# A change to a kernel

A Trainium2 kernel in raw Bass. Each change is traced through the code before it is run; then its result is given, and at the end why.

## The inputs

From the reference program:

~~~python
D_MODEL = 1024
BATCH = 1
SEQ = 256
DEPTH = 2
N_A_LAYERS = (DEPTH + 1) // 2
N_B_LAYERS = DEPTH // 2
N_DENSE = (DEPTH + 1) // 2
N_MOE = DEPTH // 2
MLA_HEADS = 8
QK_NOPE = 128
QK_ROPE = 64
V_HEAD = 128
Q_LORA = 384
KV_LORA = 256
ROPE_THETA = 10000.0
Q_BLOCK = 128
SWA_HEADS = 16
SWA_KV_HEADS = 2
SWA_HEAD_DIM = 64
WINDOW = 128
BLOCK = 128
REL_BUCKETS = 32
REL_MAX_DIST = 128
D_FF = 2816
N_EXPERTS = 8
TOP_K = 2
D_FF_EXPERT = 3584
EPS = 1e-6
NEG_INF = -1e30
kernel_name = "yoco_mla_swa_sink_t5_moe_trunk"
_drawn_inputs = setup_inputs
def setup_inputs(seed: int = 0) -> dict:
    key = jax.random.key(seed)
    ks = iter(jax.random.split(key, 40))
    f32 = jnp.float32
    def w(shape, fan_in):
        return jax.random.normal(next(ks), shape, f32) * (fan_in ** -0.5)
    def gain(shape):
        return 1.0 + 0.1 * jax.random.normal(next(ks), shape, f32)
    def small(shape, s=0.02):
        return s * jax.random.normal(next(ks), shape, f32)
    x = jax.random.normal(next(ks), (BATCH, SEQ, D_MODEL), f32)
    offset = jax.random.randint(next(ks), (BATCH, 1), 0, 1024, dtype=jnp.int32)
    positions = (offset + jnp.arange(SEQ, dtype=jnp.int32)[None, :]).astype(jnp.int32)
    kvw = SWA_KV_HEADS * SWA_HEAD_DIM
    return {
        "x": x,
        "positions": positions,
        "mla_w_in": w((N_A_LAYERS, D_MODEL, Q_LORA + KV_LORA + QK_ROPE), D_MODEL),
        "mla_g_q": gain((N_A_LAYERS, Q_LORA)),
        "mla_g_kv": gain((N_A_LAYERS, KV_LORA)),
        "mla_w_uq": w((N_A_LAYERS, Q_LORA, MLA_HEADS * (QK_NOPE + QK_ROPE)), Q_LORA),
        "mla_w_ukv": w((N_A_LAYERS, KV_LORA, MLA_HEADS * (QK_NOPE + V_HEAD)), KV_LORA),
        "mla_w_o": w((N_A_LAYERS, MLA_HEADS * V_HEAD, D_MODEL), MLA_HEADS * V_HEAD),
        "kv_g": gain((D_MODEL,)),
        "kv_w": w((D_MODEL, 2 * kvw), D_MODEL),
        "kv_b": small((2 * kvw,)),
        "swa_w_q": w((N_B_LAYERS, D_MODEL, SWA_HEADS * SWA_HEAD_DIM), D_MODEL),
        "swa_b_q": small((N_B_LAYERS, SWA_HEADS * SWA_HEAD_DIM)),
        "swa_sinks": small((N_B_LAYERS, SWA_HEADS), 0.5),
        "swa_w_o": w((N_B_LAYERS, SWA_HEADS * SWA_HEAD_DIM, D_MODEL), SWA_HEADS * SWA_HEAD_DIM),
        "swa_b_o": small((N_B_LAYERS, D_MODEL)),
        "rel_bias": small((REL_BUCKETS, SWA_HEADS), 0.5),
        "g_attn": gain((DEPTH, D_MODEL)),
        "g_ffn": gain((DEPTH, D_MODEL)),
        "ffn_w_gate": w((N_DENSE, D_MODEL, D_FF), D_MODEL),
        "ffn_w_up": w((N_DENSE, D_MODEL, D_FF), D_MODEL),
        "ffn_w_down": w((N_DENSE, D_FF, D_MODEL), D_FF),
        "moe_w_router": w((N_MOE, D_MODEL, N_EXPERTS), D_MODEL),
        "moe_w_gate": w((N_MOE, N_EXPERTS, D_MODEL, D_FF_EXPERT), D_MODEL),
        "moe_w_up": w((N_MOE, N_EXPERTS, D_MODEL, D_FF_EXPERT), D_MODEL),
        "moe_w_down": w((N_MOE, N_EXPERTS, D_FF_EXPERT, D_MODEL), D_FF_EXPERT),
        "g_final": gain((D_MODEL,)),
    }
def setup_inputs(seed=0):
    import zlib
    import numpy as np
    out = dict(_drawn_inputs(seed))
    spreads = {}
    factors = {'swa_b_q': 5.837, 'swa_sinks': 7.107}
    for name, (base, spread) in spreads.items():
        noise = np.random.default_rng([zlib.crc32(name.encode()), seed]).standard_normal(out[name].shape)
        drawn = base * np.exp(spread * noise) if base else spread * noise
        out[name] = __import__('jax').numpy.asarray(drawn.astype(out[name].dtype))
    for name, factor in factors.items():
        out[name] = (out[name] * factor).astype(out[name].dtype)
    return out
~~~

## The kernel

This version passes the check below. Parts that the changes do not touch are left out, as marked.

~~~python
from contextlib import ExitStack
import numpy as np
import concourse.bass as bass
from concourse import mybir
ALU = mybir.AluOpType
ACT = mybir.ActivationFunctionType
AX = mybir.AxisListType
F32 = mybir.dt.float32
F32R = mybir.dt.float32r
BF16 = mybir.dt.bfloat16
I32 = mybir.dt.int32
U32 = mybir.dt.uint32
P = 128
# ... lines 14 to 89 left out
class Semaphores:
    def __init__(self, sem):
# ... lines 92 to 126 left out
        self.sincos_ready = sem("sincos_ready")
        self.latq_mm = sem("latq_mm")
        self.latkv_mm = sem("latkv_mm")
        self.cq_ready = sem("cq_ready")
        self.ckv_ready = sem("ckv_ready")
        self.krope_ready = sem("krope_ready")
        self.cT_mm = sem("cT_mm")
        self.cqT_ready = sem("cqT_ready")
        self.ckvT_ready = sem("ckvT_ready")
        self.krT_ready = sem("krT_ready")
        self.qk_mm = sem("qk_mm")
        self.qk_ready = sem("qk_ready")
        self.qrope_mm = sem("qrope_mm")
        self.qrope_ready = sem("qrope_ready")
        self.ukv_v_mm = sem("ukv_v_mm")
        self.v_ready = sem("v_ready")
        self.qrT_mm = sem("qrT_mm")
        self.qrT_ready = sem("qrT_ready")
        self.score_mm = sem("score_mm")
        self.s_ready = sem("s_ready")
        self.negmax_ready = sem("negmax_ready")
        self.exp_ready = sem("exp_ready")
        self.p_ready = sem("p_ready")
        self.pT_mm = sem("pT_mm")
        self.pT_ready = sem("pT_ready")
        self.pv_mm = sem("pv_mm")
        self.oT_ready = sem("oT_ready")
        self.oT_hi_ready = sem("oT_hi_ready")
        self.oT_lo_ready = sem("oT_lo_ready")
        self.wo_hi_ready = sem("wo_hi_ready")
        self.wo_lo_ready = sem("wo_lo_ready")
        self.wo_mm = sem("wo_mm")
        self.h_attn0 = sem("h_attn0")
        self.fgu_mm = sem("fgu_mm")
        self.fsg_ready = sem("fsg_ready")
        self.fhh_ready = sem("fhh_ready")
        self.ftr_mm = sem("ftr_mm")
        self.fhhT_hi_ready = sem("fhhT_hi_ready")
        self.fhhT_lo_ready = sem("fhhT_lo_ready")
        self.whi_ready = sem("whi_ready")
        self.wlo_ready = sem("wlo_ready")
        self.xg_ready = sem("xg_ready")
        self.xhi_ready = sem("xhi_ready")
        self.fdown_mm = sem("fdown_mm")
        self.fh_added = sem("fh_added")
        self.table_step = sem("table_step")
        self.delta_ready = sem("delta_ready")
        self.onehot_ready = sem("onehot_ready")
        self.bias_mm = sem("bias_mm")
        self.bias_ready = sem("bias_ready")
        self.kT_mm = sem("kT_mm")
        self.kT_ready = sem("kT_ready")
        self.sv_mm = sem("sv_mm")
        self.sv_ready = sem("sv_ready")
        self.sq_mm = sem("sq_mm")
        self.sq_ready = sem("sq_ready")
        self.bo_added = sem("bo_added")
        self.sscore_mm = sem("sscore_mm")
        self.ss_ready = sem("ss_ready")
        self.snegmax_ready = sem("snegmax_ready")
        self.sexp_ready = sem("sexp_ready")
        self.esink_ready = sem("esink_ready")
        self.sp_ready = sem("sp_ready")
        self.spT_mm = sem("spT_mm")
        self.spT_ready = sem("spT_ready")
        self.spv_mm = sem("spv_mm")
        self.soT_ready = sem("soT_ready")
        self.swo_mm = sem("swo_mm")
        self.h_attn1 = sem("h_attn1")
        self.hT_mm = sem("hT_mm")
        self.hT_ready = sem("hT_ready")
        self.router_mm = sem("router_mm")
        self.route_mask = sem("route_mask")
        self.gate_arg = sem("gate_arg")
        self.gate_exp = sem("gate_exp")
        self.route_cum_mm = sem("route_cum_mm")
        self.counts_ready = sem("counts_ready")
        self.order_ready = sem("order_ready")
        self.piece_landed = [sem("piece_landed%d" % n) for n in range(LAPS)]
        self.ahead_loaded_a = sem("ahead_loaded_a")
# ... lines 207 to 212 stand in the diff
        self.up_mm = sem("up_mm")
        self.hh_ready = sem("hh_ready")
        self.hhT_ready = sem("hhT_ready")
        self.down_mm = sem("down_mm")
        self.y_ready_a = sem("y_ready_a")
        self.y_ready_v = sem("y_ready_v")
        self.y_last = sem("y_last")
        self.cleared = sem("cleared")
        self.sel_ready = sem("sel_ready")
        self.gath_mm = sem("gath_mm")
        self.gath_first = sem("gath_first")
        self.xgT_ready_a = sem("xgT_ready_a")
        self.xgT_ready_v = sem("xgT_ready_v")
        self.selg_ready = sem("selg_ready")
        self.sgt_mm = sem("sgt_mm")
        self.sgt_ready = sem("sgt_ready")
        self.scat_mm = sem("scat_mm")
        self.h_added = sem("h_added")
def build(nc, x, positions, w_in, g_q, g_kv, w_uq, w_ukv, w_o, kv_g, kv_w, kv_b, swa_w_q, swa_b_q,
          swa_sinks, swa_w_o, swa_b_o, rel_bias, g_attn, g_ffn, f_gate, f_up, f_down, w_router,
          e_gate, e_up, e_down, g_final, consts, out):
    with ExitStack() as ctx:
        at = {}
        def sb(name, shape, dt=F32):
            t = ctx.enter_context(nc.sbuf_tensor(name, shape, dt))
            at[name] = nc.sbuf_base - 4 * int(np.prod(shape[1:]))
            return t
        def over(name, shape, under, columns, dt=F32R):
            return nc.alloc_sbuf_tensor_at(name, shape, dt, offset=at[under] + 4 * columns)
        ps = ctx.enter_context(nc.psum_tensor("ps", [P, 8, 512], F32))
        s = Semaphores(lambda name: ctx.enter_context(nc.semaphore(name)))
        slot_landed = [s.slot0, s.slot1, s.slot2, s.slot3, s.slot4, s.slot5, s.slot6]
        ring = sb("ring", [P, RING, SLOT])
        h = sb("h", [P, TT, D])
        xn = sb("xn", [P, TT, D])
        xT = sb("xT", [P, KD, S])
        xT2 = sb("xT2", [P, KD, S])
        arena = sb("arena", [P, 12288])
        cst = sb("cst", [P, C_N])
        vecs = sb("vecs", [V_N, P])
        vecT = sb("vecT", [P, V_N])
        pos_i = sb("pos_i", [P, TT], I32)
        pos_f = sb("pos_f", [P, TT])
        stat = sb("stat", [P, 16])
        minus_half = sb("minus_half", [P, TT])
        wr = sb("wr", [P, 2 * KD - 1, NE])
        kvb_row = sb("kvb_row", [1, P])
        sinks_h = sb("sinks_h", [P, AH])
        sinks = sb("sinks", [P, AH])
        n_items = sb("n_items", [P, 2], I32)
        wide = sb("wide", [P, ITEMS_MAX], I32)
        order = sb("order", [P, NE], I32)
        ranks = sb("ranks", [P, 8, NE])
        slots = sb("slots", [P, TT, ITEMS_MAX + 1])
        gates = sb("gates", [P, TT, ITEMS_MAX + 1])
        rt = sb("rt", [P, TT, 72])
        ridx = sb("ridx", [P, TT, 8], U32)
        ident = cst[:, C_ID:C_ID + P]
        def gcol(base, k):
            return vecT[:, base + k:base + k + 1]
        used = [0]
        def carve(n, pattern=None, **dims):
            v = arena[:, used[0]:used[0] + n]
            used[0] += n
            return v.rearrange(pattern, **dims) if pattern else v
        qT = carve(MH * S, "p (k n) -> p k n", k=MH)
        probs = carve(MH * 3 * P, "p (k n) -> p k n", k=MH)
        pT = carve(2 * 3 * P, "p (k n) -> p k n", k=2)
        qrT = carve(4 * S, "p (k n) -> p k n", k=4)
        krT = carve(S)
        MLA_DEAD = used[0]
        cq = carve(TT * QL, "p (t n) -> p t n", t=TT)
        ckv = carve(TT * KVL, "p (t n) -> p t n", t=TT)
        cqT = carve(3 * S, "p (k n) -> p k n", k=3)
        ckvT = carve(2 * S, "p (k n) -> p k n", k=2)
        qr = carve(TT * MH * ROPE, "p (t n) -> p t n", t=TT)
        kr = carve(TT * P, "p (t n) -> p t n", t=TT)
        cosn = carve(TT * 2 * HALF, "p (t n) -> p t n", t=TT)
        ang = carve(6 * TT * HALF, "p (a t n) -> p a t n", a=6, t=TT)
        rtmp = carve(2 * MH * HALF, "p (a n) -> p a n", a=2)
# ... lines 293 to 327 left out
        HT_BANK = (0, 1, 6, 0)
# ... lines 329 to 371 left out
        kvw, swq, swo = rows_of(kv_w), rows_of(swa_w_q[0]), rows_of(swa_w_o[0])
        stream = [
            ("win_q", win[:, :, 0:QL], KD, QL, s.latq_mm, 2),
            ("win_kv", win[:, :, QL:QL + KVL + ROPE], KD, KVL + ROPE, s.latkv_mm, 2),
            ("uq0", wuq[:, :, 0:768], 3, 768, s.qrope_mm, 2),
            ("uq1", wuq[:, :, 768:1536], 3, 768, s.qrope_mm, 4),
            ("ukv", wukv, 2, 2048, s.ukv_v_mm, 4),
            ("wo0", wo[:, :, 0:512], KD, 512, s.wo_mm, 4),
            ("wo1", wo[:, :, 512:1024], KD, 512, s.wo_mm, 4),
        ]
        def f_cols(c):
            return min(FC, DFF - c * FC)
        units = []
        for c in range(FCH):
            nk = SLOT // 2 // f_cols(c)
            for kind in "gu":
                units += [(kind, c, k0, nk, f_cols(c)) for k0 in range(0, KD, nk)]
            if c >= 1:
                units += [("d", c - 1, half, f_cols(c - 1) // P, 512) for half in range(2)]
        units.append(("d", FCH - 1, 0, f_cols(FCH - 1) // P, D))
        NU = len(units)
        def units_of(kind, c):
            return [q for q, u in enumerate(units) if u[0] == kind and u[1] == c]
        downs = [(c, t, half, units_of("d", c)[half]) for c in range(FCH - 1) for half in range(2) for t in range(TT)]
        downs += [(FCH - 1, t, half, NU - 1) for t in range(TT) for half in range(2)]
        def used_up(q):
            if units[q][0] == "d":
                return s.fdown_mm, 1 + max(n for n, d in enumerate(downs) if d[3] == q)
            return s.fgu_mm, sum(1 for u in units[:q + 1] if u[0] != "d")
        rows_T_after = {(0, 0): units_of("g", 1)[0], (0, 1): units_of("g", 1)[1]}
        for c in range(1, FCH - 1):
            rows_T_after[(c, 0)] = units_of("d", c - 1)[1]
            rows_T_after[(c, 1)] = units_of("g", c + 1)[0]
        for t in range(TT):
            rows_T_after[(FCH - 1, t)] = units_of("d", FCH - 2)[0]
        def rows_T_of(q):
            return [ct for ct in rows_T_after if rows_T_after[ct] == q]
        BIAS_UNIT0 = 1
        assert BIAS_UNIT0 + BIAS_ROUNDS <= NU
        def bias_round_of(q):
            return q - BIAS_UNIT0 if 0 <= q - BIAS_UNIT0 < BIAS_ROUNDS else None
        def ffn_piece(kind, c):
            name, n, last = "f%s%d" % (kind, c), f_cols(c), units_of(kind, c)[-1]
            if kind == "d":
                return (name, fd[:, 4 * c:4 * c + n // P, :], n // P, D, s.wlo_ready, last + 1)
            sem, count = (s.fgu_mm, 2) if name == "fg0" else (s.wlo_ready, last + 1)
            return (name, (fg if kind == "g" else fu)[:, :, c * FC:c * FC + n], KD, n, sem, count)
        for c in range(FCH):
            stream += [ffn_piece("g", c), ffn_piece("u", c)]
            if c >= 1:
                stream.append(ffn_piece("d", c - 1))
        stream.append(ffn_piece("d", FCH - 1))
        stream += [
            ("kvw", kvw, KD, 256, s.sv_mm, 2),
            ("wq0", swq[:, 0:4, :], 4, D, s.sq_mm, 4),
            ("wq1", swq[:, 4:8, :], 4, D, s.sq_mm, 4),
            ("swo0", swo[:, :, 0:512], KD, 512, s.swo_mm, 3),
            ("swo1", swo[:, :, 512:1024], KD, 512, s.swo_mm, 4),
        ]
        DENSE = len(stream)
        where = {t[0]: n for n, t in enumerate(stream)}
        slot_of = [5, 6] + [(n - (DENSE - 2)) % 5 for n in range(DENSE - 2)]
        fill_of = [sum(1 for m in range(n + 1) if slot_of[m] == slot_of[n]) for n in range(DENSE)]
        def earlier_fill(n, slot):
            return max([m for m in range(n) if slot_of[m] == slot], default=None)
        def w_of(name):
            n = where[name]
            _, _, k, cols, _, _ = stream[n]
            return ring[:, slot_of[n], 0:k * cols].rearrange("p (k n) -> p k n", k=k)
        def weights_here(eng, name):
            n = where[name]
            eng.wait_ge(slot_landed[slot_of[n]], 16 * fill_of[n])
        def unit_of_weights(q):
            kind, c, k0, nk, cols = units[q]
            w = w_of("f%s%d" % (kind, c))
            w = w[:, :, k0 * cols:(k0 + 1) * cols] if kind == "d" else w[:, k0:k0 + nk, :]
            if q < 2:
                lo = lo_slot[slot_of[where["fg0"]]][:, q * nk * cols:(q + 1) * nk * cols]
                return [w] + [v.rearrange("p (k n) -> p k n", k=nk) for v in (head_hi[:, q, :], lo)]
            return [w] + [v[:, q % 2, 0:nk * cols].rearrange("p (k n) -> p k n", k=nk) for v in (w_hi, w_lo)]
# ... lines 452 to 457 stand in the diff
        whole = ring[:].rearrange("p a n -> p (a n)")
        def turn_of(m, first):
            return sum(1 for p_ in range(m) if p_ not in AHEAD) if first else m - OUTSIDE
        def place(m, first):
            return PIECE * ((FIRST_AT + turn_of(m, first)) % LAPS)
        def landing(m, first):
            return s.piece_landed[turn_of(m, first) % LAPS]
        def dense_under(m):
            return range(place(m, True) // SLOT, (place(m, True) + PIECE - 1) // SLOT + 1)
        def piece_here(eng, i, m, first):
            if first and m in AHEAD_A:
                eng.wait_ge(s.ahead_loaded_a, 16 * len(AHEAD_A))
            elif first and m in AHEAD_B:
                eng.wait_ge(s.ahead_loaded_b, 16)
            elif first and m in AHEAD_C:
                eng.wait_ge(s.ahead_loaded_c, 16)
            else:
                eng.wait_ge(landing(m, first), i * (16 * NP // LAPS) + 16 * (turn_of(m, first) // LAPS + 1))
        def piece(m, first):
            if first and m in AHEAD:
                return AHEAD[m]
            return whole[:, place(m, first):place(m, first) + PIECE]
        def down_row(r):
            c0 = (place(DOWN0, False) + D * r) % (LAPS * PIECE)
            return whole[:, c0:c0 + D]
        def down_pieces(r):
            return range(DOWN0 + D * r // PIECE, DOWN0 + (D * r + D - 1) // PIECE + 1)
        def last_down_row(m):
            return (PIECE * (m + 1 - DOWN0) - 1) // D
        def in_tail(r):
            return D * r + D > PIECE * (NP - DOWN0) - PIECE // 2
        def bank_of(a, j):
            return THIRDS * a + j
        def done_at(a, j, n):
            return THIRDS * a + (j + 1 if j < n - 1 else THIRDS)
        def step_of(a, j, n):
            return done_at(a, j, n) - THIRDS * a - j
        eg = e_gate[0].rearrange("e (k p) f -> p e k f", p=P)
        eu = e_up[0].rearrange("e (k p) f -> p e k f", p=P)
        ed = e_down[0].rearrange("e (a p j) n -> p e a (j n)", a=2, p=P)
        def x_gained(t, b):
            v = (fsg if t == 0 else fhh)[:, b, :]
            return v.rearrange("p (k n) -> p k n", k=4)
        def hidden_T_place(part, c, t):
            j0 = 0 if c < FCH - 1 else 4
            return part[:, j0:j0 + f_cols(c) // P, t * P:(t + 1) * P]
        def hidden_T_rows(part, c):
            j0 = 0 if c < FCH - 1 else 4
            return part[:, j0:j0 + f_cols(c) // P, :]
        def hidden_T_bank(c, t):
            c0 = 0 if c < FCH - 1 else t * f_cols(c)
            return ps[:, 4, c0:c0 + f_cols(c)].rearrange("p (j n) -> p j n", n=P)
        def both_or(c, t):
            return 2 * FCH if c == FCH - 1 else 2 * c + t + 1
        block = ctx.enter_context(nc.Block())
        @block.sync
        def _(sp):
            sp.dma_start(h[:, 0, :], x[0, 0:P, :]).then_inc(s.x_loaded0, 16)
            sp.dma_start(ident, consts[:, C_ID:C_ID + P]).then_inc(s.ident_loaded, 16)
            sp.dma_start(h[:, 1, :], x[0, P:2 * P, :]).then_inc(s.x_loaded1, 16)
            for n, (name, src, k, cols, _, _) in enumerate(stream):
                old = earlier_fill(n, slot_of[n])
                if old is not None:
                    sp.wait_ge(stream[old][4], stream[old][5])
                sp.dma_start(w_of(name), src).then_inc(slot_landed[slot_of[n]], 16)
                if name == "win_q":
                    sp.dma_start(cst[:, C_ID + P:C_N], consts[:, C_ID + P:C_N]).then_inc(s.consts_loaded, 16)
            def piece_of_expert(m, expert):
                kind, half, part = pieces[m]
                if kind == "d":
                    return ed[:, expert, half, part * PIECE:(part + 1) * PIECE]
                return (eg if kind == "g" else eu)[:, expert, part, :]
            def room_for(i, m, first):
                if first and turn_of(m, True) < LAPS:
                    for sl in dense_under(m):
                        if sl >= 5:
                            sp.wait_ge(*used_up(NU - 1))
                        else:
                            sp.wait_ge(*stream[earlier_fill(DENSE, sl)][4:6])
                    return
                if not first and m < LAPS:
                    sp.wait_ge(s.down_mm, i * (2 * TILES) + (last_down_row(m + 2 * LAPS) + 2 - 2 * TILES))
                    return
                under = m - LAPS
                if first:
                    in_ring = [p_ for p_ in range(NP) if p_ not in AHEAD]
                    under = in_ring[in_ring.index(m) - LAPS]
                kind, _, k = pieces[under]
                if k < KD - 1:
                    sp.wait_ge(s.gu_read, i * (2 * KD - 2) + ((KD - 1) * (kind == "u") + k + 1))
                else:
                    sp.wait_ge(s.gate_mm if kind == "g" else s.up_mm, i * (2 * THIRDS) + 2 * THIRDS)
            def load_item(i, expert, first):
                for m in range(NP):
                    if first and m == 5:
                        sp.wait_ge(s.spT_mm, AH)
                        for ma, room in AHEAD_A.items():
                            sp.dma_start(room, piece_of_expert(ma, expert)).then_inc(s.ahead_loaded_a, 16)
                        sp.wait_ge(s.spv_mm, MH)
                        for ma, room in AHEAD_B.items():
                            sp.dma_start(room, piece_of_expert(ma, expert)).then_inc(s.ahead_loaded_b, 16)
                    if first and m == LAPS + 1:
                        sp.wait_ge(s.swo_mm, 4)
                        sp.wait_ge(s.router_mm, 2)
                        for ma, room in AHEAD_C.items():
                            sp.dma_start(room, piece_of_expert(ma, expert)).then_inc(s.ahead_loaded_c, 16)
# ... lines 564 to 570 stand in the diff
                        sp.dma_start(piece(m, first)[:, 0:mid], src[:, 0:mid]).then_inc(landing(m, first), 16)
                        sp.dma_start(piece(m, first)[:, mid:PIECE], src[:, mid:PIECE]).then_inc(s.tail_landed, 16)
            load_item(0, 0, True)
            sp.wait_ge(s.counts_ready, 1)
            sp.wait_ge(s.order_ready, 1)
            with sp.Fori(1, NE) as i:
                load_item(i, sp.value_load(order[0:1, bass.ds(i, 1)], min_val=0, max_val=NE - 1), False)
            items = sp.value_load(n_items[0:1, 0:1], min_val=NE, max_val=ITEMS_MAX)
            for sweep in range(1, SWEEPS):
                with sp.If(items > sweep * NE):
                    with sp.Fori(0, NE) as e:
                        load_item(e + sweep * NE, sp.value_load(order[0:1, bass.ds(e, 1)], min_val=0, max_val=NE - 1), False)
                with sp.Else():
                    sp.nop()
            rows = out[0].rearrange("(t p) d -> t p d", p=P)
            sp.wait_ge(s.row_done, 1)
            sp.dma_start(rows[0], xn[:, 0, :]).then_inc(s.out_stored, 16)
            sp.wait_ge(s.row_done, 2)
            sp.dma_start(rows[1][:, 0:512], xn[:, 1, 0:512]).then_inc(s.out_stored, 16)
            sp.wait_ge(s.out_stored, 48)
        @block.gpsimd
        def _(pool):
            more = [
                (posq_i[:], positions[0:1, :].to_broadcast([P, S])),
                (kvb_row[:], kv_b[P:2 * P].rearrange("(a n) -> a n", a=1)),
                (wr[:, 0:KD, :], w_router[0].rearrange("(k p) e -> p k e", p=P)),
                (sinks_h[:], swa_sinks[0:1, :].to_broadcast([P, AH])),
            ]
            for kk in range(4):
                more.append((posk_i[32 * kk:32 * kk + 32, 0:64], positions[0:1, 64 * kk:64 * kk + 64].to_broadcast([32, 64])))
                more.append((posk_i[32 * kk:32 * kk + 32, 64:96], positions[0:1, 32 * kk:32 * kk + 32].to_broadcast([32, 32])))
            done = [0]
            def rstd(dst, src, n=1):
                done[0] += 1
                pool.wait_ge(s.ms_ready, done[0])
                nc.gpsimd.tensor_tensor(stat[:, dst:dst + n], stat[:, src:src + n], minus_half[:, 0:n], ALU.pow).then_inc(s.rstd_ready, 1)
            def rstd_rows():
                for t in range(TT):
                    rstd(4 + t, 2 + t)
            def rstd_of_halves(n, t):
                pool.wait_ge(s.half_squares, 4 * n + 2 * t + 1)
                nc.gpsimd.tensor_scalar(stat[:, 10 + t:11 + t], stat[:, 6 + t:7 + t], EPS, None, ALU.add).then_inc(s.eps_added, 1)
                rstd(4 + t, 2 + t)
            nc.gpsimd.memset(minus_half[:], -0.5).then_inc(s.pool_chain, 1)
            pool.wait_ge(s.pool_chain, 1)
            rstd_rows()
            for dst, src in more:
                pool.dma_start(dst, src).then_inc(s.biasrows_loaded, 16)
            rstd(12, 8, 2)
            rstd(14, 10, 2)
            nc.gpsimd.memset(tabs_h[:], 0.0).then_inc(s.pool_chain, 1)
            pool.wait_ge(s.pool_chain, 2)
            for kk in range(4):
                c = slice(AH * kk, AH * kk + AH)
                pool.dma_start(tabs_h[32 * kk:32 * kk + 32, 0, c], rel_bias).then_inc(s.rel_loaded, 16)
                pool.dma_start(tabs_h[32 * kk + 1:32 * kk + 32, 1, c], rel_bias[0:31, :]).then_inc(s.rel_loaded, 16)
            for i in range(MH):
                pool.wait_ge(s.oT_ready, i + 1)
                nc.gpsimd.tensor_copy(oT_hi[:, i, :], oT[:, i, :]).then_inc(s.oT_hi_ready, 1)
                pool.wait_ge(s.oT_hi_ready, i + 1)
                nc.gpsimd.tensor_tensor(oT_lo[:, i, :], oT[:, i, :], oT_hi[:, i, :].bitcast(F32), ALU.subtract).then_inc(s.oT_lo_ready, 1)
            for n in range(2):
                for t in range(TT):
                    rstd_of_halves(n, t)
            pool.wait_ge(s.sv_mm, 2)
            pool.dma_start(bo_row, swa_b_o[0:1, :].to_broadcast([P, D])).then_inc(s.rel_loaded, 16)
            pool.wait_ge(s.rel_loaded, 16 * 9)
            pool.wait_ge(s.xn_ready, 6)
            pool.wait_ge(s.xn_ready_a, 4)
            for t in range(TT):
                nc.gpsimd.tensor_tensor(h[:, t, :], h[:, t, :], bo_row, ALU.add).then_inc(s.bo_added, 1)
            pool.wait_ge(s.swo_mm, 2)
            for v in (slots[:, :, ITEMS_MAX:ITEMS_MAX + 1], ):
                nc.gpsimd.memset(v, -1.0).then_inc(s.cleared, 1)
            for v in (gates[:, :, ITEMS_MAX:ITEMS_MAX + 1], sgt[:]):
                nc.gpsimd.memset(v, 0.0).then_inc(s.cleared, 1)
            rstd_rows()
            pool.wait_ge(s.gu_read, KD - 1 + 6)
            pool.dma_start(gfin, g_final.rearrange("(a n) -> a n", a=1).to_broadcast([P, D])).then_inc(s.rel_loaded, 16)
            rstd_of_halves(2, 0)
            rstd_of_halves(2, 1)
        @block.scalar
        def _(act):
# ... lines 654 to 665 left out
            for dst, src in loads:
                act.dma_start(dst, src).then_inc(s.smalls_loaded, 16)
# ... lines 668 to 730 left out
            def w_hi_part(q):
# ... lines 732 to 735 left out
                elif q >= 4:
# ... lines 737 to 885 left out
        def _(pe):
# ... lines 887 to 1004 left out
            def wo_product(t, half, heads):
                out, c = ps[:, 2 * t + half, :], slice(t * P, (t + 1) * P)
# ... lines 1007 to 1036 left out
            def ffn_passes(out, lhs, rhs_hi, rhs_lo, nk, first, last, t):
                c = slice(t * P, (t + 1) * P)
# ... lines 1039 to 1264 left out
            swo_product(3, range(4), True, False)
            h_to_T(1, 0)
            swo_product(3, range(4, KD), False, True)
            router(0, 0)
            h_to_T(1, 1)
            router(0, 1)
            router(1, 0)
            router(1, 1)
            keep_busy(7, 512)
            keep_busy(7, 256)
            pe.wait_ge(s.route_mask, 1)
            tri, ones = cst[:, C_TRI:C_TRI + P], cst[:, C_ONE:C_ONE + P]
            m0, m1 = rt[:, 0, 8:16], rt[:, 1, 8:16]
            pe.matmul(ps[:, 1, 0:8], tri, m0, start=True, stop=True)
            pe.matmul(ps[:, 1, 8:16], ones, m0, start=True, stop=False)
            pe.matmul(ps[:, 1, 8:16], tri, m1, start=False, stop=True).then_inc(s.route_cum_mm, 1)
            pe.matmul(ps[:, 3, 0:8], ones, m0, start=True, stop=False)
            pe.matmul(ps[:, 3, 0:8], ones, m1, start=False, stop=True).then_inc(s.route_cum_mm, 1)
            keep_busy(7, 192)
            def gather(between=None):
                for k in range(KD):
                    if between and k == 5:
                        between()
                    for t in range(TT):
                        mm = pe.matmul(ps[:, GATHER_BANK + k // 4, (k % 4) * SLOTS:(k % 4 + 1) * SLOTS], xn[:, t, k * P:(k + 1) * P], sel[:, t, :],
                                       start=(t == 0), stop=(t == TT - 1))
                    if k == 3:
                        mm.then_inc(s.gath_first, 1)
                mm.then_inc(s.gath_mm, 1)
            def wide_step(bank, slots, left, right, first, last):
                thirds = [slots[:, 32 * j:32 * j + 32] for j in range(3)]
                for j in range(3):
                    pe.matmul(ps[32 * j:32 * j + 32, bank, :], thirds[j], left, start=first, stop=last)
                pe.matmul(ps[SLOTS:P, bank, :], thirds[2], right, start=first, stop=last)
                for j, cols in ((0, 0), (1, 0), (0, LASTQ), (1, LASTQ)):
                    q = 32 * j + cols // 4
                    mm = pe.matmul(ps[q:q + 32, bank + 1, 0:LASTQ], thirds[j], right[:, cols:cols + LASTQ], start=first, stop=last)
                return mm
            def products(i, kind, k, narrow, first_item):
                n = 2 if narrow else THIRDS
                m = ppos[(kind, 0, k)]
                w = piece(m, first_item)
                piece_here(pe, i, m, first_item)
                if kind == "g" and k == 0:
                    pe.wait_ge(s.xgT_ready_v, i + 2)
                if kind == "g" and k == (4 if narrow else 0):
                    pe.wait_ge(s.xgT_ready_a, i + 2)
                first, last = k == 0, k == KD - 1
                for a in range(2):
                    for j in range(n):
                        if kind == "u" and first:
                            pe.wait_ge(s.sg_ready, i * (2 * THIRDS) + done_at(a, j, n))
                        lhs = xgT[:, k, Q * j:Q * j + Q]
                        for q in range(4):
                            c0 = (4 * a + q) * CH
                            mm = pe.matmul(ps[Q * q:Q * q + Q, bank_of(a, j), 0:CH], lhs, w[:, c0:c0 + CH], start=first, stop=last)
                        if last:
                            mm.then_inc(s.gate_mm if kind == "g" else s.up_mm, step_of(a, j, n))
                if not last:
                    mm.then_inc(s.gu_read, 1)
            def scatter(i, t, last=False, nothing=False):
                if t == 0:
                    pe.wait_ge(s.y_ready_a, i + 1)
                    pe.wait_ge(s.y_ready_v, i + 1)
                    pe.wait_ge(s.sgt_ready, i + 1)
                for half in range(2):
                    j = 2 * t + half
                    if t == 1 and last:
                        pe.wait_ge(s.h_final, half + 1)
                    elif t == 1:
                        pe.wait_ge(s.h_added, i * 4 + (half + 2))
                    pe.matmul(ps[:, SCATTER_BANK[j], :], sgt[0:SLOTS, t, :],
                              cst[0:SLOTS, 0:512] if nothing else ysb[0:SLOTS, half * 512:(half + 1) * 512],
                              start=True, stop=True).then_inc(s.scat_mm, 1)
            def scatter_T(i):
                pe.wait_ge(s.selg_ready, i * 2 + 3)
                pe.wait_ge(s.h_added, i * 4 + 5)
                pe.transpose(ps[0:SLOTS, 7, 0:P], selg[:, 0, :], ident)
                pe.transpose(ps[0:SLOTS, 7, P:2 * P], selg[:, 1, :], ident).then_inc(s.sgt_mm, 1)
            def down(i, half, j, narrow, first_item):
# ... lines 1345 to 1351 stand in the diff
                    pe.wait_ge(s.sgt_ready, i + 2)
                if j == 0:
                    pe.wait_ge(s.hhT_ready, i * 2 + (half + 1))
                w = down_row(r)
                first, last = r == 0, r == 2 * TILES - 1
                if narrow:
                    lhs = hhT[:, half, j, 0:NARROW]
                    pe.matmul(ps[0:NARROW, DOWN_BANK, :], lhs, w[:, 0:512], start=first, stop=last)
                    mm = pe.matmul(ps[64:64 + NARROW, DOWN_BANK + 1, :], lhs, w[:, 512:1024], start=first, stop=last)
                else:
                    mm = wide_step(DOWN_BANK, hhT[:, half, j, :], w[:, 0:512], w[:, 512:1024], first, last)
                mm.then_inc(s.down_mm, 1)
            for q in (s.down_mm, s.gath_mm, s.gath_first, s.sgt_mm, s.scat_mm):
                pe.sem_inc(q, 1)
            pe.wait_ge(s.sel_ready, 3)
            pe.wait_ge(s.xn_ready, 8)
            found = []
            def load_items():
                pe.wait_ge(s.counts_ready, 1)
                found.append(pe.value_load(n_items[0:1, 0:1], min_val=NE, max_val=ITEMS_MAX))
            gather(load_items)
            items = found[0]
            def pe_item(i, narrow, first):
                for k in range(KD):
                    products(i, "g", k, narrow, first)
                    if k == 2:
                        scatter(i, 0, nothing=first)
                    if k == 4:
                        scatter(i, 1, nothing=first)
                for k in range(KD):
                    products(i, "u", k, narrow, first)
                    if k == 2:
                        scatter_T(i)
                for j in range(TILES):
                    down(i, 0, j, narrow, first)
                pe.wait_ge(s.sel_ready, i * 2 + 5)
                pe.wait_ge(s.hhT_ready, i * 2 + 2)
                gather()
                for j in range(TILES):
                    down(i, 1, j, narrow, first)
            many = pe.value_load(wide[0:1, 0:1], min_val=0, max_val=1)
            with pe.If(many < 1):
                pe_item(0, True, True)
            with pe.Else():
                pe_item(0, False, True)
            with nc.Fori(1, items, engines=[mybir.EngineType.PE], hint_back_edge=True,
                         head_slot={mybir.EngineType.PE: LOOP_HEAD_AT}) as i:
                many = pe.value_load(wide[0:1, bass.ds(i, 1)], min_val=0, max_val=1)
                with pe.If(many < 1):
                    pe_item(i, True, False)
                with pe.Else():
                    pe_item(i, False, False)
            scatter(items, 0, True)
            scatter(items, 1, True)
        @block.vector
        def _(dve):
            chain = [0]
            def link(ins):
                chain[0] += 1
                ins.then_inc(s.dve_chain, 1)
                dve.wait_ge(s.dve_chain, chain[0])
            squares, norms = [0], [0]
            def mean_squares(dst, src, width, n=1, tiles=1):
                squares[0] += tiles
                norms[0] += 1
                dve.wait_ge(s.ssq_ready, squares[0])
                dve.tensor_scalar(stat[:, dst:dst + n], stat[:, src:src + n], 1.0 / width, EPS, ALU.mult, ALU.add).then_inc(s.ms_ready, 1)
            def norm_rows(t, gain=None):
                mean_squares(2 + t, t, D)
                dve.wait_ge(s.rstd_ready, norms[0])
                if gain is None:
                    dve.tensor_scalar(xn[:, t, :], h[:, t, :], stat[:, 4 + t:5 + t], None, ALU.mult).then_inc(s.xn_ready, 1)
                else:
                    dve.scalar_tensor_tensor(out=xn[:, t, :], in0=h[:, t, :], scalar=stat[:, 4 + t:5 + t], in1=gain,
                                             op0=ALU.mult, op1=ALU.mult).then_inc(s.xn_ready, 1)
            def scale_lower(t):
                norms[0] += 1
                dve.wait_ge(s.rstd_ready, norms[0])
                dve.tensor_scalar(xn[:, t, 0:512], h[:, t, 0:512], stat[:, 4 + t:5 + t], None, ALU.mult).then_inc(s.xn_ready, 1)
            def evac_xT(n, t, off, dst, gain):
                dve.wait_ge(s.xT_mm, 2 * n + t + 1)
                for b in range(2):
                    src = ps[:, off + 2 * t + b, :].rearrange("p (k n) -> p k n", k=4)
                    o = dst[:, 4 * b:4 * b + 4, t * P:(t + 1) * P]
                    if gain is None:
                        dve.tensor_copy(o, src).then_inc(s.xT_ready, 1)
                    else:
                        g = vecT[:, gain + 4 * b:gain + 4 * b + 4].unsqueeze(2).to_broadcast([P, 4, P])
                        dve.tensor_tensor(o, src, g, ALU.mult).then_inc(s.xT_ready, 1)
# ... lines 1441 to 1556 left out
            def w_lo_part(q):
# ... lines 1558 to 1562 left out
                elif q >= 4:
                    dve.wait_ge(*used_up(q - 2))
                dve.tensor_tensor(lo, w, hi.bitcast(F32), ALU.subtract).then_inc(s.wlo_ready, 1)
            def evac_xT_split(t):
                dve.wait_ge(s.xT_mm, 2 + t + 1)
                for b in range(2):
                    src = ps[:, 4 + 2 * t + b, :].rearrange("p (k n) -> p k n", k=4)
                    g = vecT[:, V_GF0 + 4 * b:V_GF0 + 4 * b + 4].unsqueeze(2).to_broadcast([P, 4, P])
                    dve.tensor_tensor(x_gained(t, b), src, g, ALU.mult).then_inc(s.xg_ready, 1)
                for b in range(2):
                    part = (slice(None), slice(4 * b, 4 * b + 4), slice(t * P, (t + 1) * P))
# ... lines 1574 to 1592 left out
            def bias_out(r):
                dve.wait_ge(s.bias_mm, r + 1)
                for dst, c0, nj, m, n in ((bias1, 0, 2, C_WIN, S), (bias0, 128, 1, C_WIN + P, P)):
                    src = ps[:, 7, c0:c0 + nj * 64].rearrange("p (j k h) -> p j k h", j=nj, k=4)
                    mask = cst[:, m:m + n].rearrange("p (k j) -> p j k", k=4)[:, nj * r:nj * r + nj, :]
                    o = dst.rearrange("p h (k j) -> p j k h", k=4)[:, nj * r:nj * r + nj]
                    dve.tensor_tensor(o, src, mask.unsqueeze(3).to_broadcast([P, nj, 4, AH]), ALU.add).then_inc(s.bias_ready, 1)
# ... lines 1600 to 1650 left out
            def swa_scores(q):
# ... lines 1652 to 1658 left out
                c = slice(4 * q, 4 * q + 4)
# ... lines 1660 to 1666 left out
            def swa_norm(q):
                c = slice(4 * q, 4 * q + 4)
# ... lines 1669 to 1685 left out
            def evac_hT(t, half):
                dve.wait_ge(s.hT_mm, 2 * t + half + 1)
                src = ps[:, HT_BANK[2 * t + half], :].rearrange("p (k n) -> p k n", k=4)
                dve.tensor_copy(xT[:, 4 * half:4 * half + 4, t * P:(t + 1) * P], src).then_inc(s.hT_ready, 1)
# ... lines 1690 to 1817 left out
            for t, c in ((0, slice(0, D)), (1, slice(0, 512))):
# ... lines 1819 to 1840 left out
~~~

## The check

Each version is built for the chip and then run in the instruction-level simulator with its race detector on. The run must end, and the outputs must be finite and agree with the reference within bounds. A version can fail by a data race, a semaphore race, a deadlock, NaN or inf, wrong values, a read of memory that it has not written, or a refusal by the build. The simulator fills memory that was never written with NaN and refuses most reads of bytes that still belong to an earlier tile. The race detector takes semaphore waits and drains, with what follows from them, as order. Queue order serves between TensorE's matmuls and transposes, except in the row-tile case below; on another engine it does not order a compute instruction's write after an earlier compute instruction's read, whatever the distance. It also counts as data races, when nothing orders them, two engines on one PSUM bank and 32-partition quadrant, reads included; two matmuls from different row tiles of one tiling mode into one bank and quadrant; and two Pool instructions in which different Q7 cores both read or both write the same 16 partitions, the cores being counted from each operand's start partition. A wait on an engine's compute instruction covers its earlier compute instructions. Most reads of SBUF or PSUM bytes last written under another tensor's name are refused, padding included.

## Change 1, to the kernel above

~~~diff
--- before.py
+++ after.py
@@ -207,6 +207,7 @@
         self.ahead_loaded_b = sem("ahead_loaded_b")
         self.ahead_loaded_c = sem("ahead_loaded_c")
         self.tail_landed = sem("tail_landed")
+        self.comb_landed = sem("comb_landed")
         self.gu_read = sem("gu_read")
         self.gate_mm = sem("gate_mm")
         self.sg_ready = sem("sg_ready")
@@ -452,6 +453,10 @@
         pieces = [(kind, 0, k) for kind in "gu" for k in range(KD)]
         pieces += [("d", half, part) for half in range(2) for part in range(TILES * D // PIECE)]
         NP = len(pieces)
+        COMBED, TEETH = NP - 2, 8
+        FULL_COMBS = [slice(r, P, TEETH) for r in range(TEETH - 1)]
+        HALF_COMBS = [slice(r, P, 2 * TEETH) for r in (TEETH - 1, 2 * TEETH - 1)]
+        COMBS = FULL_COMBS + HALF_COMBS
         DOWN0 = 2 * KD
         assert NP % LAPS == 0 and KD == LAPS
         ppos = {p_: m for m, p_ in enumerate(pieces)}
@@ -564,7 +569,11 @@
                     if first and m in AHEAD:
                         continue
                     room_for(i, m, first)
-                    if m < NP - 1:
+                    if m == COMBED:
+                        room, src = piece(m, first), piece_of_expert(m, expert)
+                        for rows in COMBS:
+                            sp.dma_start(room[rows, :], src[rows, :]).then_inc(s.comb_landed, 16)
+                    elif m < NP - 1:
                         sp.dma_start(piece(m, first), piece_of_expert(m, expert)).then_inc(landing(m, first), 16)
                     else:
                         src, mid = piece_of_expert(m, expert), PIECE // 2
@@ -1345,7 +1354,10 @@
                 r = half * TILES + j
                 for m in down_pieces(r):
                     if r == 0 or m not in down_pieces(r - 1):
-                        piece_here(pe, i, m, first_item)
+                        if m == COMBED:
+                            pe.wait_ge(s.comb_landed, i * (16 * len(COMBS)) + 16 * len(COMBS))
+                        else:
+                            piece_here(pe, i, m, first_item)
                 if in_tail(r) and not in_tail(r - 1):
                     pe.wait_ge(s.tail_landed, i * 16 + 16)
                 if r == 0:
~~~

### Trace

1. The hunks in order.
   - Hunk 1 adds one semaphore, `comb_landed`.
   - Hunk 2 defines `COMBED = NP - 2`, `TEETH = 8`, seven slices of step 8, two slices of step 16, and `COMBS`, which joins them.
   - Hunk 3 changes the SP load of piece `COMBED`. One DMA that incremented `landing(m, first)` becomes nine partition-strided DMAs that increment `comb_landed`. The ring columns are unchanged.
   - Hunk 4 makes PE in `down` wait on `comb_landed` for that piece, in place of `piece_here`.

2. Sizes. The lines that define `PIECE`, `TILES` and `LAPS` are left out, but the printed ones fix them. `eg[:, expert, part, :]` is a row of D_FF_EXPERT = 3584 columns and fills one piece, so PIECE = 3584. `ed` splits 3584 rows as a=2, p=128, j=14, so TILES = 14. Hence `TILES * D // PIECE` = 14·1024/3584 = 4, and NP = 16 + 2·4 = 24. `assert NP % LAPS == 0 and KD == LAPS` gives LAPS = 8. So COMBED = 22, the piece ("d", half 1, part 2).

3. Do the nine DMAs cover all partitions once? Slices r = 0..6 with step 8 give 16 partitions each, 112 in all. Slices 7 and 15 with step 16 give 8 each, and together they are the partitions equal to 7 mod 8. 112 + 16 = 128, with no overlap. Source and destination use the same `rows`, so each row lands where the single DMA put it.

4. Is the strided destination legal? `room[rows, :]` has partitions in dim 0 with step 8 (or 16), then 3584 contiguous floats. The Trainium skill's DMA page says that the DGE takes the partition from dim 0 and warns about later dims that step partitions; here the later dim stays in its row. The rule of stepping exactly one row is stated for compute engines. Each DMA has 16 or 8 rows in its outer dim, far below the descriptor limit. Nothing printed points to a refusal.

5. Does the new wait cover the nine? `pe.wait_ge(s.comb_landed, i * (16 * len(COMBS)) + 16 * len(COMBS))` is 144 for i = 0, 288 for i = 1, 1152 for i = 7. SP issues 9·16 = 144 per item. The value is the full total, so no partial set of completions can meet it, provided the next item's combs are not yet in flight. Those are issued only after `room_for`, which for m = 22 waits on the reading of u piece 14 of the same item. PE reaches that piece after it has finished the earlier item. This count closes.

6. Does `down` ask at the right row? Piece 22 holds down columns 21504 to 25087, so rows 21 to 24 touch it. `down_pieces(20)` ends at column 21503, which is piece 21; `down_pieces(21)` is {22}. So the wait runs once per item, before row 21. `in_tail(r)` needs 1024r + 1024 > 26880, first true at r = 26, unaffected.

7. What else did the removed increment feed? The old line `sp.dma_start(piece(m, first), ...).then_inc(landing(m, first), 16)` added 16 to `piece_landed[turn_of(m, first) % LAPS]` for piece 22 too. The other pieces still wait through `eng.wait_ge(landing(m, first), i * (16 * NP // LAPS) + 16 * (turn_of(m, first) // LAPS + 1))`. That formula contains 16·24/8 = 48 per lap semaphore per item, so it counts every one of the 24 pieces, piece 22 included. Piece 23 keeps its share through the first of its two halves. Is the semaphore that piece 22 shared now short?

8. Numbers. Write T = 22 − OUTSIDE for the turn of piece 22 in item 0. The definition of `OUTSIDE` is left out; `turn_of` counts pieces not in `AHEAD` in the first item and uses `m - OUTSIDE` later, so the turns run on continuously if OUTSIDE is the number of ahead pieces, which the formula of the passing kernel needs. The next user of semaphore T % 8 is turn T + 8 = 24 + 6 − OUTSIDE, which is piece 6 of item 1. PE there waits for 48 + 16·((6 − OUTSIDE)//8 + 1) = 16·(T//8 + 2). Turns T%8, ..., T, T + 8 number T//8 + 2, but turn T now adds nothing. Once piece 6 has landed the value is 16·(T//8 + 1), short by 16.

9. Could a later load make up the 16? The next increment of that semaphore is piece 14 of item 1 (turn T + 16), which goes to the same ring place. Before it SP runs `room_for(1, 14, False)`: `under` = 6, kind "g", k = 6, so `sp.wait_ge(s.gu_read, i * (2 * KD - 2) + ((KD - 1) * (kind == "u") + k + 1))` is `gu_read` ≥ 14 + 7 = 21. PE raises `gu_read` to 21 only after the matmuls of g piece 6 of item 1, and those stand behind the `piece_here` of step 8. PE waits for SP's load of piece 14, and SP waits for PE's reading of piece 6. Nothing breaks the circle.

10. Does execution get to that point? Pieces 0 to 5 of item 1 use other lap semaphores: turns T + 2 to T + 7 do not equal T mod 8, so their counts are whole. SP loads piece 6 of item 1 after `down_mm` ≥ 28 + (24 + 2 − 28) = 26. That value is the initial 1 plus rows 0 to 24 of item 0, which PE passes. PE's loop starts at 1 and runs to `items`, at least NE = 8, and SP's `Fori(1, NE)` loads item 1 unconditionally. So item 1 always runs.

11. What if piece 22 were in `AHEAD`, whose definition is left out? Then `continue` would skip the combs for item 0, and PE's wait for 144 would have only item 1's combs to meet it, which SP issues after room that PE has yet to free. That also stops, so the finding does not hang on the unseen table.

12. Is a race met before the stop? In item 0 the combs wait for the same `room_for` as the old single load, and PE reads rows 21 to 24 after all 144 increments. No read or write in item 0 loses its order: the removed increment had its own waiter replaced. The next use of the short semaphore is the wait that is never met, so no early passage through it arises.

13. Weighing. Coverage, the comb count and ring reuse all hold. The certain fault is the unadjusted cumulative count on the lap semaphore: at g piece 6 of item 1 PE waits for 16 more than has landed, while SP is held by `gu_read` ≥ 21. The other engines then wait on PE. A minor doubt is the build's view of a partition-strided DMA. The forecast is a deadlock on every schedule.

Verdict before the run: it deadlocks (chance of passing: 3 in 100).

### Result

The version deadlocked.

~~~text
DeadlockException: Deadlock detected!
simulate(): machine quiescent with 46 timeline(s) still parked — deadlock:
  core 0 I-1529: parked on SemWait { wait: SyncWait { sync_type: semaphore, id: 227, ant_name: Some("gate_mm"), wait_mode: sem_ge_reg, wait_value: None, wait_reg: Some("Activation_tmp_1526") }, receive_overhead_ns: 8 }
  core 0 I-303: parked on SemWait { wait: SyncWait { sync_type: semaphore, id: 226, ant_name: Some("gu_read"), wait_mode: sem_ge_reg, wait_value: None, wait_reg: Some("SP_tmp_300") }, receive_overhead_ns: 0 }
  core 0 I-5143: parked on SemWait { wait: SyncWait { sync_type: semaphore, id: 215, ant_name: Some("piece_landed2"), wait_mode: sem_ge_reg, wait_value: None, wait_reg: Some("PE_tmp_5097") }, receive_overhead_ns: 29 }
[cut]
~~~

## Trying a fix

Steps 7 to 9 found this fault: the wait parked on "piece_landed2" is PE's at g piece 6, short by 16, and the one on "gu_read" is SP's before piece 14. A repair can restore piece 22's 16; the last comb can carry them.

~~~diff
--- before.py
+++ after.py
@@ -572,6 +572,8 @@
                     if m == COMBED:
                         room, src = piece(m, first), piece_of_expert(m, expert)
-                        for rows in COMBS:
+                        for rows in COMBS[:-1]:
                             sp.dma_start(room[rows, :], src[rows, :]).then_inc(s.comb_landed, 16)
+                        rows = COMBS[-1]
+                        sp.dma_start(room[rows, :], src[rows, :]).then_inc(landing(m, first), 16)
                     elif m < NP - 1:
                         sp.dma_start(piece(m, first), piece_of_expert(m, expert)).then_inc(landing(m, first), 16)
@@ -1355,8 +1357,7 @@
                 for m in down_pieces(r):
                     if r == 0 or m not in down_pieces(r - 1):
+                        piece_here(pe, i, m, first_item)
                         if m == COMBED:
-                            pe.wait_ge(s.comb_landed, i * (16 * len(COMBS)) + 16 * len(COMBS))
-                        else:
-                            piece_here(pe, i, m, first_item)
+                            pe.wait_ge(s.comb_landed, (i + 1) * (16 * (len(COMBS) - 1)))
                 if in_tail(r) and not in_tail(r - 1):
                     pe.wait_ge(s.tail_landed, i * 16 + 16)
~~~

Piece 22 again adds 16 to its lap semaphore, so the 48 per item in `piece_here` holds. The other eight combs add 128 per item to `comb_landed`, and PE waits for both full counts before row 21. The next piece on that semaphore is loaded only after `down_mm` shows row 24 read. Nine DMAs still cover all 128 partitions. The remaining risk is a fault in later items that the early stop hid, which looks small. Chance of passing: 92 in 100.

The patched version passed the check.

The pass confirms that with piece 22's 16 restored every later lap wait is met, and that both counts order the nine combs before row 21; the patched version was not run on a chip. The patch cures the fault and gives up no comb: eight report on `comb_landed`, the ninth on the lap semaphore. The log names only the semaphores; the places "g piece 6" and "before piece 14" are worked out from the printed formulas, with `OUTSIDE`, which is left out, taken as the number of ahead pieces.

## Why change 1 failed

The deciding rule is the code's own: a cumulative count needs every increment that it counts. `piece_here` charges every piece of an item (in item 0, those not in `AHEAD`) to the eight lap semaphores. Before the change each such piece paid exactly once, through its one DMA on `landing(m, first)` or, for piece 23, through its first half. The debugging page of the Trainium skill lists unsatisfiable semaphore waits as a cause of hangs, so a chip would hang too (not run).

The trace in hindsight. The forecast was right. Steps 7 to 9 decided it: the removed increment, the shortfall of 16 and the circle through `gu_read` hold. Steps 2 and 8 rest on left-out definitions of `PIECE`, `LAPS`, `OUTSIDE` and `AHEAD`; the parked lap semaphore agrees with an `OUTSIDE` of 4, since turn 18 leaves 2 modulo 8. The result settles step 11's doubt: PE stops on a lap semaphore, not on `comb_landed`. Step 13's minor doubt about strided DMAs is settled too: the patched version keeps all nine and builds.

To carry over. When a DMA's increment moves to a new semaphore, check every later wait on the old one whose cumulative formula still counts that DMA, into the next item, not just the wait for the moved piece.
